# A change to a kernel

A Trainium2 kernel in raw Bass. Each change is traced through the code before it is run; then its result is given, and at the end why.

## The inputs

From the reference program:

~~~python
D_MODEL = 1024
BATCH = 1
SEQ = 512
DEPTH = 1
EPS = 1e-6
D_MIX = D_MODEL
HG_HEADS = 4
HG_DK = 128
HG_DV = 128
HG_WIDTH = HG_HEADS * HG_DV
HG_CHUNK = 64
NSA_HEADS = 8
NSA_KV_GROUPS = 2
NSA_HD = 64
NSA_WIDTH = NSA_HEADS * NSA_HD
NSA_KV = NSA_KV_GROUPS * NSA_HD
CMP_BLOCK = 32
CMP_STRIDE = 16
CMP_HIDDEN = 256
SEL_BLOCK = 64
N_SEL = 16
WINDOW = 512
Q_BLOCK = 128
ROPE_THETA = 10000.0
N_EXPERTS = 64
TOP_K = 8
N_GROUPS = 8
TOPK_GROUPS = 4
EXPERT_HIDDEN = 256
SHARED_HIDDEN = 256
ROUTED_SCALE = 2.5
EXPERT_BLOCK = 128
IN_SPLITS = (HG_WIDTH,) * 4 + (NSA_WIDTH,) + (NSA_KV,) * 6 + (3 * NSA_HEADS,)
IN_COLS = 4 * HG_WIDTH + NSA_WIDTH + 6 * NSA_KV + 3 * NSA_HEADS
DEPTH_2 = 2
HEAD_DIM = 64
N_Q_HEADS = 8
N_KV_HEADS = 2
ATTN_WIDTH = N_Q_HEADS * HEAD_DIM
KV_WIDTH = N_KV_HEADS * HEAD_DIM
LRU_HEADS = 4
LRU_WIDTH = LRU_HEADS * HEAD_DIM
CONV_GROUPS = 4
CONV_WIDTH = CONV_GROUPS * HEAD_DIM
MIX_WIDTH = ATTN_WIDTH + LRU_WIDTH + CONV_WIDTH
WINDOW_2 = 128
def setup_inputs(seed=0):
    out = dict(first_inputs(seed))
    for name, value in second_inputs(seed + 1).items():
        if name != "x":
            out[name + "_2"] = value
    return out
def setup_inputs(seed=0):
    import zlib
    import numpy as np
    out = dict(_drawn_inputs(seed))
    spreads = {}
    factors = {'norm1_g': 2.745,
     'hg_norm_g': 5.719,
     'cmp_pos_k': 8.0,
     'cmp_b1_k': 44.363,
     'cmp_b1_v': 43.662,
     'attn_sinks_2': 3.595,
     'lru_gate_a_b_2': 25.472,
     'lru_gate_x_b_2': 8.0,
     'g_final_2': 8.108,
     'cmp_pos_v': 6.705,
     'norm2_g': 3.924}
    for name, (base, spread) in spreads.items():
        noise = np.random.default_rng([zlib.crc32(name.encode()), seed]).standard_normal(out[name].shape)
        drawn = base * np.exp(spread * noise) if base else spread * noise
        out[name] = __import__('jax').numpy.asarray(drawn.astype(out[name].dtype))
    for name, factor in factors.items():
        out[name] = (out[name] * factor).astype(out[name].dtype)
    return out
~~~

## The kernel

This version passes the check below. Parts that the changes do not touch are left out, as marked.

~~~python
from contextlib import ExitStack, contextmanager
import numpy as np
import concourse.bass as bass
from concourse import mybir
F32 = mybir.dt.float32
F32R = mybir.dt.float32r
I32 = mybir.dt.int32
U32 = mybir.dt.uint32
BF16 = mybir.dt.bfloat16
ACT = mybir.ActivationFunctionType
ALU = mybir.AluOpType
AX = mybir.AxisListType
# ... lines 13 to 20 left out
E, TOPK, GROUPS, TOPG = 64, 8, 8, 4
EH = 256
BLK = 128
NBLK = S * TOPK // BLK + E
ROUTED_SCALE = 2.5
AHEAD = 6
# ... lines 27 to 37 left out
CONST_COLS = [
    ("ident", 128), ("before", 128), ("rot", 128), ("cos", 512), ("sin", 512), ("levels", 8 * 128), ("causal", 128),
    ("cmp_add", 4 * 31), ("cmp_keep", 31), ("lower8", 64), ("experts", E), ("iota", 1), ("slots", BLK), ("pairs", NBLK // 2),
]
def offsets(cols):
    out, at = {}, 0
# ... lines 44 to 56 left out
def in_pairs(eng, n, body, first=0):
    if n // 2 > first:
        with eng.Fori(first, n // 2) as r:
# ... lines 60 to 63 left out
class Modulation:
    CHUNK = 1024
    def __init__(self, k, w, at, row, b, out, wk, slots=2, name=""):
        self.nc, self.w, self.at, self.row, self.b, self.out = k.nc, w, at, row, b, out
        self.slots, self.wk = slots, wk
        self.dots = k.sb(f"mod{name}_dots", [P, KD])
        self.loaded = [k.sem(f"mod{name}_loaded{s}") for s in range(slots)]
        self.summed, self.finished = k.sem(f"mod{name}_rows_summed"), k.sem(f"mod{name}_finished")
    def free(self, dve):
        dve.sem_inc(self.summed, self.slots)
        dve.sem_inc(self.finished, 1)
    def load(self, dma, g, pieces):
        for i in pieces:
            dma.wait_ge(self.summed, KD * g + i + 1)
            dma.dma_start(self.wk[:, i % self.slots, :],
                          self.w[bass.ds(KD * g + (KD * self.at + i), 1)].rearrange("a p k -> (a p) k"))\
                .then_inc(self.loaded[i % self.slots], 16)
    def multiply(self, dve, g, pieces):
        n = self.slots
# ... lines 83 to 89 left out
    def finish(self, dve, g):
        at = KD * self.at
        dve.wait_ge(self.summed, KD * g + KD + self.slots)
        self.nc.vector.tensor_tensor(self.out[:, bass.ds(KD * g + at, KD)], self.dots[:], self.b[:, bass.ds(KD * g + at, KD)], ALU.add)\
            .then_inc(self.finished, 1)
LOG_EXP = "natural_log_exp_and_others"
class Weights:
# ... lines 97 to 104 left out
    def load(self, sp, n, s, src):
# ... lines 106 to 108 left out
        if len(src.shape) == 3:
            dst = dst.rearrange("p (a n) -> p a n", a=src.shape[1])
# ... lines 111 to 201 left out
class ExpertWeights:
# ... lines 203 to 209 left out
    def load_up_half(self, sp, s, e, j):
        sp.dma_start(self.raw[:, s, j].rearrange("p (k n) -> p k n", k=KD // 2),
                     self.t["exp_gu"][bass.ds(e, 1), :, j * KD // 2:(j + 1) * KD // 2, :].rearrange("a p k n -> (a p) k n"))\
# ... lines 213 to 216 left out
    def load_down(self, sp, s, e):
        sp.dma_start(self.raw[:, s, 2].rearrange("p (k n) -> p k n", k=2),
                     self.t["exp_dn"][bass.ds(e, 1)].rearrange("a p k n -> (a p) k n")).then_inc(self.down_in[s], 16)
# ... lines 220 to 233 left out
    def split_down_low(self, engine, eng, r, s, j):
        eng.wait_ge(self.d_high, 4 * r + 2 * s + j + 1)
        eng.wait_ge(self.y_done, 2 * r + s)
        engine.tensor_tensor(self.dn_low[:, j, :], self.down_piece(s, j), self.dn_high[:, j, :].bitcast(F32), ALU.subtract)\
            .then_inc(self.d_low[j], 1)
    def wait_up(self, sp, r, s):
        sp.wait_ge(self.w_low, 4 * r + 2 * s - 2)
    def wait_down(self, sp, r, s):
        for j in range(2):
            sp.wait_ge(self.d_low[j], 2 * r + s - 1)
class Tables:
    def __init__(self, k):
        self.k, self.nc = k, k.nc
        self.vals, self.late = k.sb("vals", [P, TT, 11, E], BF16), k.sb("late", [P, 2, TT, 11], BF16)
        self.sum = k.sb("sum", [P, TT, 11])
        self.block, self.is_here, self.of_block = k.sb("block", [P, TT, E]), k.sb("is_here", [P, TT, E], BF16), k.sb("of_block", [P, TT, 11, E], BF16)
        self.matrix = k.sb("matrix", [P, 2, TT, BLK], BF16)
        self.table = k.sb("table", [P, NBLK + AHEAD, 3])
        self.all, self.ends = k.sb("all", [P, BLK], BF16), k.sb("ends", [P, 9], BF16)
        self.picked, self.at = k.sb("picked", [P, TT, E]), k.sb("at", [P, TT * E + E])
        self.ps = k.psum("table", 1)
        self.here, self.found, self.compared, self.done, self.ready = (
            k.sem(n) for n in ("here", "found", "compared", "table_done", "table_ready"))
    def find_late(self, dve, r, s):
        v, n = self.nc.vector, 2 * r + s
        at = 2 * r + (s - E)
        dve.wait_ge(self.done, n - 1)
        v.tensor_scalar(self.is_here[:], self.block[:], self.k.c("slots")[:, bass.ds(n - 1, 1)], None, ALU.is_equal).then_inc(self.here, 1)
        dve.wait_ge(self.here, 3 * at + 1)
        v.tensor_tensor(self.of_block[:], self.vals[:], self.is_here[:].unsqueeze(2).broadcast_to([P, TT, 11, E]), ALU.mult)\
            .then_inc(self.here, 1)
        dve.wait_ge(self.here, 3 * at + 2)
        v.tensor_reduce(self.sum[:], self.of_block[:], AX.X, ALU.add).then_inc(self.here, 1)
        dve.wait_ge(self.here, 3 * at + 3)
        v.tensor_copy(self.late[:, s], self.sum[:]).then_inc(self.found, 1)
        dve.wait_ge(self.found, at + 1)
    def compare(self, dve, r, s, at):
        n = 2 * r + s
        if not (isinstance(n, int) and n < 2):
            dve.wait_ge(self.done, n - 1)
        shape = [P, TT, BLK]
        self.nc.vector.tensor_tensor(self.matrix[:, s], self.k.c("slots").unsqueeze(1).broadcast_to(shape),
                                     at.unsqueeze(2).broadcast_to(shape), ALU.is_equal).then_inc(self.compared, 1)
    def multiply(self, pe, r, s, vals):
        n = 2 * r + s
        pe.wait_ge(self.compared, n + 1)
        if not (isinstance(n, int) and n < 1):
            pe.wait_ge(self.ready, n)
        out = self.ps[:, 0, 0:9]
        self.nc.tensor.matmul(out, self.all[:], self.ends[:], start=True, stop=False)
        for c in range(TT):
            m = self.nc.tensor.matmul(out, self.matrix[:, s, c, :], vals(c), start=False, stop=c == TT - 1)
        m.then_inc(self.done, 1)
    def read(self, dve, r, s):
        v, n = self.nc.vector, 2 * r + s
        dve.wait_ge(self.done, n + 1)
        v.tensor_reduce(self.table[:, bass.ds(n, 1), :].rearrange("p a q -> p (a q)"),
                        self.ps[:, 0, 0:9].rearrange("p (q i) -> p q i", i=3), AX.X, ALU.add).then_inc(self.ready, 1)
    def index(self, out, n, which):
        return self.nc.gpsimd.tensor_copy(out, self.table[:, bass.ds(n, 1), which:which + 1].rearrange("p a q -> p (a q)"))
    def scale(self, n):
        return self.table[:, bass.ds(n, 1), 2:3].rearrange("p a q -> p (a q)")
class Kernel:
    def __init__(self, nc, t):
        self.nc, self.t = nc, t
        sb = nc.alloc_sbuf_tensor
        self.xT = sb("xT", [P, KD, S], F32)
        self.vec = sb("vec", [P, NVEC], F32)
        self.con = sb("con", [P, NCON], F32)
        self.ones = sb("ones", [P, P], F32)
        self.eps = sb("eps", [P, 1], F32)
# ... lines 305 to 324 left out
    def sb(self, name, shape, dt=F32):
        return self.nc.alloc_sbuf_tensor(self.tag + name, shape, dt)
# ... lines 327 to 331 left out
    def c(self, name):
        lo, hi = CON[name]
        return self.con[:, lo:hi]
# ... lines 335 to 351 left out
    def second_mod(self, at, wk, slots=2, name=""):
        return Modulation(self, self.t["w_mod"], at, self.c_row[:], self.v("b_mod"), self.mod_all[:], wk, slots, name)
    def gated_layer(self, h, sq, shift, gate, w_gu, w_dn, then, beside=None, late=False):
        nc, xT, w = self.nc, self.xT, self.weights
# ... lines 356 to 358 left out
        with self.stage("ffn"):
# ... lines 360 to 379 left out
            with nc.Block() as block:
                @block.sync
                def _(sp):
                    def up(r, s):
                        w.load(sp, 2 * r + s, s, w_gu[bass.ds(2 * r + s, 1)].rearrange("a p k n -> (a p) (k n)"))
                    def down(r, s):
                        w.load(sp, 2 * r + s + FT, s, w_dn[bass.ds(4 * r + 2 * s, 2)].rearrange("a p n -> p a n"))
                    if beside:
# ... lines 388 to 396 left out
                        with sp.Fori(0, rounds) as g:
# ... lines 398 to 403 left out
                def _(pe):
# ... lines 405 to 422 left out
                    def down_piece(r, s, a, n, **flags):
                        x = [t_[:, bass.ds(4 * r + 2 * s + a, 1), :].rearrange("p a t -> p (a t)") for t_ in (hid_high, hid_low)]
# ... lines 425 to 446 left out
                    if late:
                        with pe.Fori(1, HALF - 1) as r:
# ... lines 449 to 460 left out
                    with pe.Fori(1, HALF // 2) as r:
# ... lines 462 to 465 left out
                def ahead(eng, split, finish, first, before_last=None, after_last=None):
# ... lines 467 to 471 left out
                    if before_last:
                        if first < HALF - 1:
                            with eng.Fori(first, HALF - 1) as r:
# ... lines 475 to 478 left out
                    else:
                        with eng.Fori(first, HALF) as r:
                            up(r)
                    with eng.Fori(HALF + 1, ALL // 2) as r:
# ... lines 483 to 488 left out
                    def split(r, s):
                        w.split_high(act, r, s)
# ... lines 491 to 516 left out
                def _(pool):
                    def hidden_high(r, s):
                        pool.wait_ge(hid_done, 2 * r + s + 3)
                        pool.sem_inc(hid_seen, 1)
                        nc.gpsimd.tensor_copy(hid_high[:, bass.ds(2 * r + s, 1), :].rearrange("p a t -> p (a t)"), sg[:, s, :])\
# ... lines 522 to 524 left out
                def _(dve):
                    dve.sem_inc(hid_done, 2)
                    def split(r, s):
                        w.split_low(dve, r, s)
                    def finish(r, s):
# ... lines 530 to 534 left out
                        part = lambda x: x[:, bass.ds(n, 1), :].rearrange("p a t -> p (a t)")
# ... lines 536 to 540 left out
                    if beside:
# ... lines 542 to 551 left out
                        with dve.Fori(0, rounds) as g:
# ... lines 553 to 583 left out
    def first_mixer(self):
        nc, t, xT = self.nc, self.t, self.xT
        with ExitStack() as ctx:
            ctx.enter_context(self.stage("pieces"))
            w = self.weights = Weights(self)
            first_row = self.sb("first_row", [P, D])[:]
            tile = lambda name, shape, dt=F32: ctx.enter_context(nc.sbuf_tensor(name, shape, dt))
# ... lines 591 to 628 left out
            vals = lambda tile, c, lo, n: proj[:, tile, c * P + lo:c * P + lo + n]
            chunks = lambda b: ps[:, 3:7, :].rearrange("p b (c t) -> p (b c) t", t=P)
            at_chunks = at[:].rearrange("p h (c t) -> p (h c) t", t=P)
            level_mask = lambda i: self.c("levels")[:, i * P:(i + 1) * P].rearrange("p (a t) -> p a t", a=1)\
                .broadcast_to([P, HEADS * TT, P])
# ... lines 634 to 668 left out
            FIRST = 4
            ROWS = 7
            row_slots = [flat(proj[:, FIRST + 2 * j:FIRST + 2 * j + 2, :]) for j in range(ROWS)]
            first_w = kk_at[:].rearrange("p (a m) t -> p a (m t)", a=2).rearrange("p a (k n) -> p a k n", k=KD)
            hn = [proj[:, n, :] for n in range(IN_TILES - KD, IN_TILES)]
            first_bank = lambda at_: bank(at_ if at_ < FIRST else at_ % 3)
# ... lines 675 to 680 left out
            with nc.Block() as block:
                @block.sync
                def _(sp):
# ... lines 684 to 733 left out
                    sp.wait_ge(mod_c.summed, KD + mod_c.slots)
# ... lines 735 to 754 left out
                def _(pe):
# ... lines 756 to 761 left out
                    def first_tiles():
# ... lines 763 to 771 left out
                        for k in range(KD):
# ... lines 773 to 775 left out
                            for i in range(FIRST):
# ... lines 777 to 779 left out
                    def project(i, ks=range(KD)):
# ... lines 781 to 783 left out
                        for k in ks:
                            if i == FIRST:
# ... lines 786 to 825 left out
                    def hidden(n, name, pieces):
# ... lines 827 to 877 left out
                    for i in range(FIRST, 9):
# ... lines 879 to 899 left out
                    hidden(0, "hid_k", (8, 9))
# ... lines 901 to 905 left out
                    hidden(1, "hid_v", (11, 12))
# ... lines 907 to 954 left out
                    def multiply(i):
# ... lines 956 to 966 left out
                        for c in range(qt + 1):
                            for g in range(2):
                                m = mm(ps[64 * g:64 * g + 64, 6, to], vals(VS + b - 1, c, 64 * g, 64), pt[:, (2 * c + g) * n:(2 * c + g + 1) * n],
# ... lines 970 to 977 left out
                    def sums_of_chunk(c):
                        out = free(f"sv{c}")
                        for hd in range(HEADS):
                            m = mm(out[:, hd * P:(hd + 1) * P], kend_t[:, c, hd * P:(hd + 1) * P], vals(HI0 + hd, c, 0, P), start=True, stop=True)
                        m.then_inc(misc_done, 1)
                    def recurrent(hd):
                        out = free(f"o{hd}")
                        for c in range(TT):
                            r = slice(c * P, (c + 1) * P)
                            m = mm(out[:, r], vals(HI0 + hd, c, 0, P), at[:, hd, r], start=True, stop=c == 0)
# ... lines 988 to 1048 left out
                def _(act):
                    a = nc.scalar.activation
                    def split(n, tiles=0, outs=0):
                        act.wait_ge(w.loaded[n % 2], 16 * (n // 2 + 1))
                        if tiles:
                            act.wait_ge(tile_done, tiles)
                        if outs:
                            act.wait_ge(out_used, outs)
                        a(w.high[:, n % 2], w.raw[:, n % 2], ACT.Copy).then_inc(w.high_done, 1)
# ... lines 1058 to 1199 left out
                    for i in range(ITEMS + 2):
                        if i >= 4 and i - 4 == last_of[items[i - 4][0]]:
                            out_to_high(items[i - 4][0])
                        if i == 0:
                            act.wait_ge(mod_b.summed, KD + mod_b.slots)
# ... lines 1205 to 1232 left out
                def _(dve):
                    v = nc.vector
                    chain = Chain(dve, chain_s)
                    def split(n):
                        if n - 1 in RAW:
                            dve.wait_ge(w.low_done, n)
                        dve.wait_ge(w.high_done, splits.index(n) + 1)
                        v.tensor_tensor(w.low[:, n % 2], w.raw[:, n % 2], w.high[:, n % 2].bitcast(F32), ALU.subtract)\
                            .then_inc(w.low_done, 1)
# ... lines 1242 to 1247 left out
                    def grow(i):
# ... lines 1249 to 1254 left out
                        v.tensor_tensor(to, to, span[:, :, 0:1].broadcast_to([P, n, m]), ALU.mult)
                        v.tensor_tensor(ko, ko, span[:, :, 1:2].broadcast_to([P, n, m]), ALU.mult)
# ... lines 1257 to 1267 left out
                    def position(n):
                        y = x[:, n].rearrange("p g (c l) -> p g c l", l=16)
                        b = pos[:, n].unsqueeze(1).unsqueeze(1).broadcast_to([P, 2, N_CMP, 16])
                        v.tensor_tensor(y, y, b, ALU.add).then_inc(pos_added, 1)
                    seen = pc[:, :, :, 0:N_CMP]
                    wide = lambda z: z.unsqueeze(3).broadcast_to([P, TT, 8, N_CMP])
                    def compressed_top():
                        dve.wait_ge(pc_zeroed, 1)
                        dve.wait_ge(cmp_scored, 1)
                        mask = self.c("cmp_add").rearrange("p (c k) -> p c k", c=TT).unsqueeze(2).broadcast_to([P, TT, 4, N_CMP])
# ... lines 1278 to 1284 left out
                    def compressed_scale():
# ... lines 1286 to 1290 left out
                        keep = self.c("cmp_keep").unsqueeze(1).broadcast_to([P, 8, N_CMP])
# ... lines 1292 to 1300 left out
                    def low_h(n):
# ... lines 1302 to 1327 left out
                    for n in range(3):
                        low_h(n)
                    split(2)
                    for n in range(3, KD):
                        low_h(n)
# ... lines 1333 to 1422 left out
                    def find_top(i):
# ... lines 1424 to 1427 left out
                        mask = self.c("causal").unsqueeze(1).broadcast_to([P, len(heads), P])
# ... lines 1429 to 1498 left out
    def second_mixer(self, layer, then):
        nc, t, xT, w = self.nc, self.t, self.xT, self.weights
# ... lines 1501 to 1503 left out
        STEPS, FIRST = 2 * TT, IN_TILES_2 - 2 * TT
        gate = self.mod[:, 40:48]
        with ExitStack() as ctx:
            tile = lambda name, shape, dt=F32: ctx.enter_context(nc.sbuf_tensor(f"{name}_{layer}", shape, dt))
            hh, hl = tile("mix_high", [P, KD, S], F32R), tile("mix_low", [P, KD, S], F32R)
            proj = tile("proj2", [P, IN_TILES_2, S])
            vals = proj[:, 3, :].rearrange("p (c f) -> p c f", c=TT)
# ... lines 1511 to 1533 left out
            (conv_done, gate_ps, gated, loga, tanh_done, decay_done, mult_in, rooted, hidden, hid_high, hid_low) = self.sems(
                "conv_done gate_products gated log_a tanh_done decay_done mult_in rooted hidden hid_high hid_low")
# ... lines 1536 to 1542 left out
            with nc.Block() as block:
# ... lines 1544 to 1554 left out
                def _(pe):
# ... lines 1556 to 1604 left out
                    def multiply(i):
# ... lines 1606 to 1611 left out
                        for b in range(blocks(i)):
                            for g in range(2):
                                mm = nc.tensor.matmul(psO[group(g), to], vals[:, lo + b, group(g)], pt[:, b, 2 * g * P:2 * g * P + 2 * P],
# ... lines 1615 to 1629 left out
                    for i in range(6, FIRST):
                        project(i)
                    for i in range(STEPS):
# ... lines 1633 to 1635 left out
                        project(FIRST + i)
# ... lines 1637 to 1673 left out
                def _(act):
                    a = nc.scalar.activation
                    def split(n):
                        if 2 <= n < SLABS + 2:
                            act.wait_ge(tile_done, 2 * n - 2)
                            act.sem_inc(w.used, 1)
                        w.split_high(act, 0, n)
# ... lines 1681 to 1722 left out
                    for i in range(STEPS):
# ... lines 1724 to 1733 left out
                        elif i:
                            evacuate(FIRST + i)
# ... lines 1736 to 1742 left out
                        if i == 5:
                            act.wait_ge(hidden, 1)
# ... lines 1745 to 1749 left out
                    for n in range(2):
                        act.wait_ge(hidden, 2 + n)
# ... lines 1752 to 1760 left out
                def _(dve):
                    v = nc.vector
                    chain = Chain(dve, chain_s)
                    def split(n):
                        w.split_low(dve, 0, n)
# ... lines 1766 to 1778 left out
                    def scale(i):
# ... lines 1780 to 1782 left out
                        v.tensor_tensor(seen(i), seen(i), four(fac, i).unsqueeze(2).broadcast_to([P, 4, blocks(i) * P]), ALU.mult)\
# ... lines 1784 to 1822 left out
                    for i in range(STEPS):
# ... lines 1824 to 1841 left out
                        if i == 4:
                            split(7)
                            dve.wait_ge(evacuated, 10)
                            v.tensor_tensor(flat(th), flat(xc), proj[:, 8:10, :].rearrange("p n t -> p (n t)"), ALU.mult).then_inc(hidden, 1)
# ... lines 1846 to 1857 left out
                    for n in range(2):
                        dve.wait_ge(evacuated, 15 + n)
                        v.tensor_tensor(proj[:, 14 + n, :], proj[:, 14 + n, :], proj[:, 12 + n, :], ALU.mult).then_inc(hidden, 1)
# ... lines 1861 to 1894 left out
    def moe(self, expert_tiles, then):
        nc = self.nc
        with ExitStack() as ctx:
            tile = lambda name, shape, dt=F32: ctx.enter_context(nc.sbuf_tensor(name, shape, dt))
# ... lines 1899 to 1903 left out
            with self.stage("weights"):
                weights, tables = ExpertWeights(self, expert_tiles), Tables(self)
                weights.dn_high = dn_high
# ... lines 1907 to 1910 left out
                self.route(hid, hT, wg, xg, gathered, late_expert, used_pairs, weights, tables)
                self.experts(hid, hT, wg, even, then, xg, gathered, late_expert, block_expert, used_pairs, weights, tables)
    def route(self, hid, hT, wg, xg, gathered, late_expert, used_pairs, weights, tables):
# ... lines 1914 to 1916 left out
        with self.stage("route"):
            xn = self.sb("xn", [P, 4, S])
            rows = weights.raw[:, 1, 0:2].rearrange("p j n -> p (j n)").rearrange("p (c n) -> p c n", c=TT)
# ... lines 1920 to 1930 left out
            (wr_loaded, shared_loaded, xn_ready, h_done, expert_logits, logits_out, token_logits, scored, chain_s, rows_turned, rows_copied,
             rows_stored, picked_s, places, constants, vals_done, up, silu_done, hidden, idx_ready, cleared, kept) = self.sems(
                "wr_loaded shared_loaded xn_ready h_done expert_logits logits_out token_logits scored chain rows_turned rows_copied "
                "rows_stored picked places constants vals_done up silu_done hidden idx_ready cleared kept")
            cut = lambda x: x[:].rearrange("p c e -> p (c e)")
            with nc.Block() as block:
                @block.sync
                def _(sp):
                    sp.dma_start(wr[:], t["router_w"]).then_inc(wr_loaded, 16)
                    sp.dma_start(wg[:], t["sh_gu"]).then_inc(shared_loaded, 16)
                    for j in range(2):
                        weights.load_up_half(sp, 0, 0, j)
# ... lines 1943 to 1945 left out
                    weights.load_down(sp, 0, 0)
                    weights.load_down(sp, 1, 1)
                    sp.wait_ge(rows_stored, 16 * TT)
                    weights.load_up(sp, 1, 1)
                @block.tensor
                def _(pe):
# ... lines 1952 to 1995 left out
                    for n in range(2):
                        tables.multiply(pe, 0, n, lambda c: tables.vals[:, c, 1:10, n])
# ... lines 1998 to 2000 left out
                def _(act):
# ... lines 2002 to 2014 left out
                    for j in range(2):
                        weights.split_high(nc, act, 0, 0, j)
# ... lines 2017 to 2021 left out
                def _(pool):
                    g = nc.gpsimd
                    g.memset(xg[:], 0.0).then_inc(cleared, 1)
                    for q in (1, 4):
                        g.tensor_copy(tables.vals[:, :, q, :], self.c("iota").unsqueeze(2).broadcast_to([P, TT, E]))
                        for c in range(TT):
                            g.memset(tables.vals[:, c, q + 1, :], 128.0 * c - S)
                    g.memset(tables.vals[:, :, 3, :], 0.0)
# ... lines 2030 to 2037 left out
                    for n in range(2):
# ... lines 2039 to 2041 left out
                        self.gather(xg[:, n, :], idx[n]).then_inc(gathered[n], 16)
                @block.vector
                def _(dve):
# ... lines 2045 to 2052 left out
                    bias = self.v("router_bias").unsqueeze(1).broadcast_to([P, TT, E])
# ... lines 2054 to 2059 left out
                    other = gs[:].unsqueeze(2).broadcast_to([P, TT, GROUPS, GROUPS])
                    own = gs[:].unsqueeze(3).broadcast_to([P, TT, GROUPS, GROUPS])
                    lower = self.c("lower8").rearrange("p (a b) -> p a b", a=8).unsqueeze(1).broadcast_to([P, TT, 8, 8])
# ... lines 2063 to 2070 left out
                    chain(v.tensor_tensor(cg(choice), cg(choice),
                                          rank[:].rearrange("p c g -> p (c g)").unsqueeze(2).broadcast_to([P, TT * GROUPS, 8]),
# ... lines 2073 to 2085 left out
                    chain(v.tensor_tensor(tables.vals[:, :, 6, :], rank_at[:], picked512[:], ALU.subtract))
# ... lines 2087 to 2089 left out
                    chain(v.scalar_tensor_tensor(out=w[:], in0=w[:], scalar=ROUTED_SCALE,
                                                 in1=tot[:].unsqueeze(2).broadcast_to([P, TT, E]), op0=ALU.mult, op1=ALU.mult))
                    for i in (7, 8):
                        chain(v.tensor_copy(tables.vals[:, :, i, :], w[:]))
                        chain(v.tensor_tensor(w[:], w[:], tables.vals[:, :, i, :], ALU.subtract))
                    chain(v.tensor_copy(tables.vals[:, :, 9, :], w[:]))
# ... lines 2096 to 2098 left out
                    v.scalar_tensor_tensor(out=tables.vals[:, :, 0, :], in0=at, scalar=1.0, in1=fits[:], op0=ALU.add, op1=ALU.mult)\
                        .then_inc(vals_done, 1)
                    dve.wait_ge(vals_done, 1)
                    for n in range(2):
                        tables.compare(dve, 0, n, tables.vals[:, :, 0, n])
                    for n in range(2):
                        tables.read(dve, 0, n)
                    weights.split_low(nc, dve, 0, 0, 0)
                    dve.wait_ge(up, 2)
                    dve.wait_ge(silu_done, 1)
                    v.tensor_tensor(hid[:, 0, :], sg[:], ps[:, FOUR + 2, :], ALU.mult).then_inc(hidden, 1)
    def gather(self, out, idx):
        return self.nc.gpsimd.indirect_dma_start(out=out, out_offset=None, in_=self.h_rows,
                                                 in_offset=bass.IndirectOffsetOnAxis(ap=idx[:, 0:1], axis=0),
                                                 bounds_check=S - 1, oob_is_err=False)
    def experts(self, hid, hT, wg, even, then, xg, gathered, late_expert, block_expert, used_pairs, weights, tables):
        nc, xT, t, w = self.nc, self.xT, self.t, self.weights
        gate, g = self.mod[:, 40:48], self.v("final_g")
        next_g, next_scale, next_w = then
        R, R_ALWAYS = NBLK // 2, E // 2
        FIRST = R_ALWAYS - AHEAD // 2
        H = KD // 2
        with self.stage("experts"):
            raw = weights.raw
            high, low = weights.high, weights.low
# ... lines 2124 to 2129 left out
            weights.dn_low = self.sb("dn_low", [P, 2, D], F32R)
# ... lines 2131 to 2140 left out
            w_low, y_done = weights.w_low, weights.y_done
# ... lines 2142 to 2165 left out
            def used(eng):
                eng.wait_ge(late_found, 1)
                return eng.value_load(used_pairs[0:1, 0:1], min_val=R_ALWAYS, max_val=R)
            def pipelined(eng, steps, late_steps=None, start=0, between=None, after=None):
                with eng.Fori(start, FIRST) as r:
                    for s in range(2):
                        for ahead, step in steps:
                            step(r + (s + ahead) // 2, (s + ahead) % 2)
                pairs = used(eng)
                def late(r, between=None):
                    for s in range(2):
                        for ahead, step in late_steps or steps:
                            on, q = (s + ahead) // 2, (s + ahead) % 2
                            if on == 0:
                                step(r, q)
                                if s == 1 and between and step is after:
                                    between()
                                    between = None
                            else:
                                with eng.If(r + on < pairs):
                                    step(r + on, q)
                with eng.Fori(FIRST, R_ALWAYS - (1 if between else 0)) as r:
                    late(r)
                if between:
                    late(R_ALWAYS - 1, between)
                with eng.If(pairs > R_ALWAYS):
                    with eng.Fori(R_ALWAYS, R) as r:
                        with eng.If(r < pairs):
                            late(r)
            with nc.Block() as block:
                @block.sync
                def _(sp):
                    def up(r, s, e):
                        weights.wait_up(sp, r, s)
                        weights.load_up(sp, s, e)
                    def down(r, s, e):
                        weights.wait_down(sp, r, s)
                        weights.load_down(sp, s, e)
                    up(1, 0, 2)
                    with sp.Fori(1, R_ALWAYS - 1) as r:
# ... lines 2206 to 2209 left out
                    up(R_ALWAYS - 1, 1, E - 1)
                    down(R_ALWAYS - 1, 0, E - 2)
                    down(R_ALWAYS - 1, 1, E - 1)
                    sp.wait_ge(back, 1)
                    pairs = used(sp)
                    with sp.If(pairs > R_ALWAYS):
                        with sp.Fori(R_ALWAYS, R) as r:
                            with sp.If(r < pairs):
                                e0 = sp.value_load(block_expert[0:1, bass.ds(2 * r, 1)], min_val=0, max_val=E - 1)
                                e1 = sp.value_load(block_expert[0:1, bass.ds(2 * r + 1, 1)], min_val=0, max_val=E - 1)
# ... lines 2220 to 2255 left out
                            rows_there(j)
                            if j == 7:
                                sp.wait_ge(up_done, 2)
                            else:
                                sp.wait_ge(summed, sum_at[j - 3, c])
                            load_row(j, c)
                @block.gpsimd
                def _(pool):
                    nc.gpsimd.memset(eps2[:], EPS * EPS).then_inc(gain_s, 1)
                    def gather(r, s):
                        n = 2 * r + s
                        pool.wait_ge(x_turned, n - 1)
                        pool.wait_ge(tables.ready, n + 1)
                        tables.index(idx[s][:], n, 0).then_inc(idx_ready, 1)
                        pool.wait_ge(idx_ready, n - 1)
                        pool.sem_inc(idx_seen, 1)
                        self.gather(xg[:, s, :], idx[s]).then_inc(gathered[s], 16)
                    def scatter(r, s):
                        n = 2 * r + s
                        if not (isinstance(n, int) and n < 2):
                            pool.wait_ge(stored[s], 16 * r)
                            pool.sem_inc(y_free, 1)
                        tables.index(out_idx[s][:], n, 1).then_inc(out_idx_ready, 1)
                        pool.wait_ge(out_idx_ready, n + 1)
                        pool.wait_ge(y_high, n + 2)
                        pool.sem_inc(y_seen, 1)
# ... lines 2282 to 2301 stand in the diff
                    with pool.If(pairs > R_ALWAYS):
# ... lines 2303 to 2308 stand in the diff
                    for s in range(2):
                        pool.wait_ge(stored[s], 16 * pairs)
                    pool.sem_inc(all_stored, 1)
                @block.tensor
                def _(pe):
                    def turn_x(r, s):
                        n = 2 * r + s
                        pe.wait_ge(gathered[s], 16 * (r + 1))
                        pe.wait_ge(x_low, n + 1)
                        if isinstance(n, int) and n == E + 1:
                            pe.wait_ge(up_silu, 1)
                        for k in range(KD):
                            mm = nc.tensor.transpose(psX[:, k // 4, (k % 4) * P:(k % 4 + 1) * P], xg[:, s, k * P:(k + 1) * P], ident)
                        mm.then_inc(x_turned, 1)
                    def gate_up(r, s):
                        n = 2 * r + s
                        pe.wait_ge(x_low, n + 2)
                        for j in range(2):
                            pe.wait_ge(w_low, 2 * n + j + 1)
                            for k in range(H):
                                c = slice((H * j + k) * P, (H * j + k + 1) * P)
                                mm = self.mm3(psG[:, s, :], (xh[:, s, c], xl[:, s, c]), (high[:, j, k, :], low[:, j, k, :]),
                                              start=j == k == 0, stop=j == 1 and k == H - 1)
                            mm.then_inc(gu_done, 1)
                    def turn_h(r, s):
                        pe.wait_ge(hid_done, 2 * r + s + 1)
                        for k in range(2):
                            mm = nc.tensor.transpose(psH[:, 0, k * P:(k + 1) * P], sg[:, s, k * P:(k + 1) * P], ident)
                        mm.then_inc(h_turned, 1)
                    def down(r, s):
# ... lines 2339 to 2341 left out
                        for k in range(2):
                            pe.wait_ge(weights.d_low[k], n + 1)
                            c = slice(k * P, (k + 1) * P)
                            for half in range(2):
                                o = slice(half * S, (half + 1) * S)
                                mm = self.mm3(psY[:, half, :], (ht[:, 0, c], ht[:, 1, c]), (weights.dn_high[:, k, o], weights.dn_low[:, k, o]),
                                              start=k == 0, stop=k == 1)
                        mm.then_inc(y_done, 1)
                    def table(r, s):
                        tables.multiply(pe, r, s, lambda c: tables.vals[:, c, 1:10, bass.ds(2 * r + s, 1)].rearrange("p q a -> p (q a)"))
# ... lines 2352 to 2370 left out
                    steps = [(0, turn_h), (1, gate_up), (2, turn_x), (0, down)]
# ... lines 2372 to 2376 left out
                    pipelined(pe, steps + [(AHEAD, table)], steps + [(AHEAD, late_table)], start=1, between=lambda: shared_up(0), after=turn_h)
# ... lines 2378 to 2418 left out
                def _(act):
                    act.sem_inc(y_high, 1)
                    def split(r, s, j):
                        n = 2 * r + s
                        if isinstance(n, int) and n == 0:
                            return
                        act.wait_ge(gu_done, 2 * n + j - 1)
                        weights.split_high(nc, act, r, s, j)
# ... lines 2427 to 2433 left out
                    def copy_x(r, s):
# ... lines 2435 to 2442 left out
                    copy_x(0, 0)
                    copy_x(0, 1)
# ... lines 2445 to 2451 left out
                    def split_down(r, s):
                        weights.split_down_high(nc, act, r, s)
                    for s in range(2):
                        split_down(0, s)
# ... lines 2456 to 2458 left out
                        copy_x(1, s)
                        split(1, s, 1)
                        copy_y(0, s)
                    pipelined(act, [(0, split_down), (0, copy_h), (2, lambda r, s: split(r, s, 0)), (1, silu), (2, copy_x),
# ... lines 2463 to 2488 left out
                def _(dve):
# ... lines 2490 to 2499 left out
                        chain(v.scalar_tensor_tensor(out=junk[:], in0=incl[:], scalar=spare[:], in1=self.ones[:, 0:E],
                                                     op0=ALU.is_le, op1=ALU.mult, accum_out=eb[:]))
                        chain(v.tensor_scalar(late_expert[:], eb[:], float(E - 1), None, ALU.min))
                        chain(v.tensor_scalar(half[:], incl[:, E - 1:E], 0.5, float(E // 2), ALU.mult, ALU.add))
                        chain(v.scalar_tensor_tensor(out=rest[:], in0=self.c("pairs"), scalar=half[:], in1=self.ones[:, 0:NBLK // 2],
                                                     op0=ALU.is_lt, op1=ALU.mult, accum_out=eb[:]))
                        chain(v.tensor_copy(used_pairs[:], eb[0:1, :]))
                    def place_late_pairs():
                        chain(v.tensor_scalar(expert_order[:], place, float(BLK), None, ALU.is_ge))
                        for j in range(2, S // BLK):
                            chain(v.scalar_tensor_tensor(out=expert_order[:], in0=place, scalar=float(j * BLK), in1=expert_order[:],
                                                         op0=ALU.is_ge, op1=ALU.add))
                        chain(v.scalar_tensor_tensor(out=place, in0=expert_order[:], scalar=float(-BLK), in1=place, op0=ALU.mult, op1=ALU.add))
                        chain(v.scalar_tensor_tensor(out=tables.vals[:, :, 10, :], in0=place, scalar=1.0, in1=tables.picked[:],
                                                     op0=ALU.add, op1=ALU.mult))
                        chain(v.tensor_scalar(first[:], first[:], float(E - 1), None, ALU.add))
                        chain(v.tensor_tensor(part[:], expert_order[:], first[:].unsqueeze(1).broadcast_to([P, TT, E]), ALU.add))
                        chain(v.scalar_tensor_tensor(out=part[:], in0=expert_order[:], scalar=1.0, in1=part[:], op0=ALU.is_ge, op1=ALU.mult))
                        chain(v.tensor_tensor(tables.block[:], part[:], tables.picked[:], ALU.mult))
                        dve.sem_inc(late_found, 1)
                    def split(r, s, j):
                        weights.split_low(nc, dve, r, s, j)
                    def hidden(r, s):
                        dve.wait_ge(silu_done, 2 * r + s + 1)
                        nc.vector.tensor_tensor(sg[:, s, :], sg[:, s, :], psG[:, s, EH:2 * EH], ALU.mult).then_inc(hid_done, 1)
                    def low_h(r, s):
# ... lines 2526 to 2532 stand in the diff
                        half = lambda x: x[:, s, :].rearrange("p (b n) -> p b n", b=2)
                        nc.vector.tensor_tensor(half(xl), psX[:], half(xh).bitcast(F32), ALU.subtract).then_inc(x_low, 1)
                    def compare(r, s):
                        tables.compare(dve, r, s, tables.vals[:, :, 0, bass.ds(2 * r + s, 1)].rearrange("p c a -> p (c a)"))
                    def compare_late(r, s):
                        tables.find_late(dve, r, s)
                        tables.compare(dve, r, s, tables.late[:, s, :, 10])
# ... lines 2540 to 2546 stand in the diff
                    for n in range(2):
                        compare(1, n)
                    copy_x(0, 1)
                    read(1, 0)
                    find_late_blocks()
                    split(0, 1, 0)
                    hidden(0, 0)
                    read(1, 1)
                    compare(2, 0)
                    split(0, 1, 1)
                    place_late_pairs()
                    for s in range(2):
                        if s == 1:
                            dve.wait_ge(experts_out, 1)
                            v.tensor_copy(block_expert[:], psH[0:1, 0, 0:P]).then_inc(back, 1)
                        split_down(0, s)
                        split(1, s, 0)
                        hidden((s + 1) // 2, (s + 1) % 2)
                        low_h(0, s)
                        copy_x(1, s)
                        read(2 + s, 0)
                        compare(2 + s, 1)
                        split(1, s, 1)
                        read(2 + s, 1)
                        if s == 0:
                            compare(3, 0)
                    pipelined(dve, steps(compare), steps(compare_late), start=1)
                    def add(j, c):
                        if j == 1:
                            dve.wait_ge(row_in[0][c], 16)
                        else:
                            dve.wait_ge(summed, sum_at[j - 1, c])
                        dve.wait_ge(row_in[j][c], 16)
                        v.tensor_tensor(acc[:, c, :], row(0, c) if j == 1 else acc[:, c, :], row(j, c), ALU.add).then_inc(summed, 1)
                    def into_x(c):
                        dve.wait_ge(turned, c + 1)
                        for n in range(KD):
                            o = xT[:, n, cols(c)]
                            v.scalar_tensor_tensor(out=o, in0=out(c, n), scalar=gate[:, n:n + 1], in1=o, op0=ALU.mult, op1=ALU.add)\
                                .then_inc(added, 1)
                    def reduce(c):
                        dve.wait_ge(weighed, KD * (c + 1))
                        v.tensor_reduce(red[:, c, :], sq[:, :, cols(c)].rearrange("p n t -> p t n"), AX.X, ALU.add).then_inc(reduced, 1)
                    v.tensor_tensor(gain[:], g, g, ALU.mult).then_inc(gain_s, 1)
                    dve.wait_ge(gain_s, 2)
                    v.tensor_scalar(gain[:], gain[:], EPS, None, ALU.add).then_inc(gain_s, 1)
                    v.scalar_tensor_tensor(out=self.pre[:], in0=next_scale, scalar=1.0, in1=next_g, op0=ALU.add, op1=ALU.mult)\
                        .then_inc(pre_s, 1)
                    dve.wait_ge(pre_s, 1)
                    v.tensor_tensor(self.pre[:], self.pre[:], g, ALU.mult)
                    for j in range(1, 5):
                        if j == 3:
                            dve.wait_ge(up_done, 2)
                            dve.wait_ge(up_silu, 1)
                            v.tensor_tensor(hid[:, 1, :], hid[:, 1, :], psX[:, 1, :], ALU.mult).then_inc(hidden_done, 1)
                        for c in range(TT):
# ... lines 2603 to 2615 left out
def pair_groups(w):
    k, n = w.shape
    return np.ascontiguousarray(w.reshape(k // P, P, n // 256, 256).transpose(2, 1, 0, 3))
def constants():
# ... lines 2620 to 2651 left out
    put("lower8", np.broadcast_to((g[None, :] < g[:, None]).reshape(1, 64), (P, 64)))
    put("experts", np.broadcast_to(np.arange(E)[None, :], (P, E)))
    put("iota", p[:, None])
    put("slots", np.arange(1, BLK + 1)[None, :])
# ... lines 2656 to 2666 left out
def layout(i):
    i = {k: np.asarray(v) for k, v in i.items()}
    w = i["w_in"][0]
    at = np.cumsum([0, 512, 512, 512, 512, 512, 128, 128, 128, 128, 128, 128, 24])
# ... lines 2671 to 2673 left out
    a = {"xT": np.ascontiguousarray(i["x"][0].T), "w_ada": by_row(i["w_ada"][0]), "w_in": pair_groups(fm),
         "c_row": np.ascontiguousarray(np.broadcast_to(i["c"], (P, D))), "c_row_2": np.ascontiguousarray(np.broadcast_to(i["c_2"], (P, D))),
# ... lines 2676 to 2693 left out
    at = np.cumsum([0, 512, 128, 128, 256, 256, 256, 256, 256])
# ... lines 2695 to 2714 left out
    for row in (i["router_bias"][0], i["attn_sinks_2"].reshape(2, 8)[:, PAIRS_2].reshape(-1)):
        cols.append(np.broadcast_to(row[None, :], (P, row.size)))
# ... lines 2717 to 2720 left out
def build(nc, t):
    k = Kernel(nc, t)
    k.first_mixer()
    with ExitStack() as ctx:
        ctx.enter_context(k.stage("stream"))
        tile = lambda name, shape, dt=F32: nc.sbuf_tensor("expert_" + name, shape, dt)
# ... lines 2727 to 2729 left out
        k.weights = Weights(k)
# ... lines 2731 to 2746 left out
def kernel(**inputs):
# ... lines 2748 to 2751 left out
    t = {name: nc.dram_tensor("in_" + name, a.shape, mybir.dt.from_np(a.dtype), kind="ExternalInput").ap()
# ... lines 2753 to 2757 left out
~~~

## The check

Each version is built for the chip and then run in the instruction-level simulator with its race detector on. The run must end, and the outputs must be finite and agree with the reference within bounds. A version can fail by a data race, a semaphore race, a deadlock, NaN or inf, wrong values, a read of memory that it has not written, or a refusal by the build. The simulator fills memory that was never written with NaN and refuses most reads of bytes that still belong to an earlier tile. The race detector takes semaphore waits and drains, with what follows from them, as order. Queue order serves between TensorE's matmuls and transposes, except in the row-tile case below; on another engine it does not order a compute instruction's write after an earlier compute instruction's read, whatever the distance. It also counts as data races, when nothing orders them, two engines on one PSUM bank and 32-partition quadrant, reads included; two matmuls from different row tiles of one tiling mode into one bank and quadrant; and two Pool instructions in which different Q7 cores both read or both write the same 16 partitions, the cores being counted from each operand's start partition. A wait on an engine's compute instruction covers its earlier compute instructions. Most reads of SBUF or PSUM bytes last written under another tensor's name are refused, padding included.

## Change 1, to the kernel above

~~~diff
--- before.py
+++ after.py
@@ -2282,20 +2282,25 @@
                         nc.gpsimd.indirect_dma_start(out=self.y_rows, out_offset=bass.IndirectOffsetOnAxis(ap=out_idx[s][:, 0:1], axis=0),
                                                      in_=y[:, s, :], in_offset=None, bounds_check=S * TOPK - 1, oob_is_err=False)\
                             .then_inc(stored[s], 16)
+                    def split_down(r, s):
+                        weights.split_down_low(nc.gpsimd, pool, r, s, 1)
                     gather(1, 0)
                     gather(1, 1)
                     pool.wait_ge(late_found, 1)
                     pool.sem_inc(y_free, 2)
                     for s in range(2):
+                        split_down(0, s)
                         gather(2, s)
                         scatter(0, s)
                     with pool.Fori(1, R_ALWAYS - 2) as r:
                         for s in range(2):
+                            split_down(r, s)
                             gather(r + 2, s)
                             scatter(r, s)
                     pairs = used(pool)
                     with pool.Fori(R_ALWAYS - 2, R_ALWAYS) as r:
                         for s in range(2):
+                            split_down(r, s)
                             with pool.If(r + 2 < pairs):
                                 gather(r + 2, s)
                             scatter(r, s)
@@ -2303,6 +2308,7 @@
                         with pool.Fori(R_ALWAYS, R) as r:
                             with pool.If(r < pairs):
                                 for s in range(2):
+                                    split_down(r, s)
                                     with pool.If(r + 2 < pairs):
                                         gather(r + 2, s)
                                     scatter(r, s)
@@ -2526,7 +2532,7 @@
                         dve.wait_ge(h_high, 2 * r + s + 1)
                         nc.vector.tensor_tensor(ht[:, 1, :], psH[:, 0, 0:EH], ht[:, 0, :].bitcast(F32), ALU.subtract).then_inc(h_low, 1)
                     def split_down(r, s):
-                        for j in range(2):
+                        for j in range(1):
                             weights.split_down_low(nc.vector, dve, r, s, j)
                     def copy_x(r, s):
                         dve.wait_ge(x_high, 2 * r + s + 1)
@@ -2540,7 +2546,7 @@
                     def read(r, s):
                         tables.read(dve, r, s)
                     def steps(compare):
-                        return [(0, low_h), (0, split_down), (2, lambda r, s: split(r, s, 0)), (AHEAD, compare), (1, hidden), (2, copy_x),
+                        return [(0, split_down), (0, low_h), (2, lambda r, s: split(r, s, 0)), (AHEAD, compare), (1, hidden), (2, copy_x),
                                 (2, lambda r, s: split(r, s, 1)), (AHEAD, read)]
                     split(0, 0, 1)
                     copy_x(0, 0)
~~~

### Trace

1. The hunks, in order.
 - Pool: a new `split_down(r, s)` calls `split_down_low(nc.gpsimd, pool, r, s, 1)`. It touches `dn_low[:, 1]`, raw piece 1 of slot s, `dn_high[:, 1]`, `d_high`, `y_done` and `d_low[1]`. It is called in the prologue, in the Fori from 1, and in the Fori over the last two always-rounds.
 - Pool, late rounds: the same call.
 - DVE `split_down`: `range(2)` becomes `range(1)`, so only `d_low[0]` remains there.
 - DVE `steps`: `split_down` now comes before `low_h`.

2. Operands. `engine.tensor_tensor(self.dn_low[:, j, :], self.down_piece(s, j), self.dn_high[:, j, :].bitcast(F32), ALU.subtract)` has three SBUF operands. The Trainium skill's PSUM page bars GpSimd only from PSUM. The two inputs and the output cover all partitions, so each Q7 core stays on its own 16. The operation is an elementwise fp32 subtract, as before, so the low parts keep their values.

3. Counts on `d_low[1]`. Pool calls give n=0,1 in the prologue, n=2..59 in the Fori (rounds 1..29), n=60..63 for rounds 30 and 31, then two per round with `r < pairs`. Each n occurs once. PE `down` waits `weights.d_low[k], n + 1`: n=0 needs 1, n=30 needs 31, n=63 needs 64. No other engine increments `d_low[1]` now, since DVE dropped j=1. No mixed increments meet a wait.

4. Are the Pool's inputs ready? It waits `d_high, 4 * r + 2 * s + j + 1`: 2 at n=0, 4 at n=1, 62 at n=30. That is the second ACT high split of that n, and ACT needed the loaded raw data for it. The reading engine changes while the wait value stays. The body of `split_down_high` is left out, but its counts are unchanged.

5. Can the buffers be overwritten early?
 - Raw: `wait_down` checks both `d_low[j]` at n-1. Reloading n=2 into slot 0 needs 1, which is the Pool's n=0 split finished.
 - `dn_low[:, 1]`: the Pool waits `y_done >= n`, so `down(n-1)` has read it; that also orders the Pool's own previous write.
 - `dn_high[:, 1]`: `down(n-1)` waited `d_low[1] >= n`, so an ACT wait for `y_done >= n` or for `d_low[1] >= n` covers the Pool read. ACT must already await PE's reads of that same buffer.

6. Does a cycle form in the Pool prologue? The Pool passes gathers n=2,3, then `late_found`, which DVE raises before its own `split_down(0, 0)`. Pool split n=0 needs `y_done >= 0` and ACT. Then gather n=4 needs `x_turned >= 3` and `ready >= 5`. Split n=1 needs `y_done >= 1`, from `down(0,0)`, whose `d_low[1] >= 1` came before that gather. It closes.

7. A middle trip, n=30. Pool scatter(29) waits `y_high >= 31`, which is ACT's initial 1 plus 30 copies; copy 29 follows `down(29)`. Split(30) needs `y_done >= 30`, already true then. Gather(34) needs `x_turned >= 33`, which is `turn_x(32)`; PE lists it before `down(30)` in the same step. Gather also needs `ready >= 35`, and DVE reads table 34 at step 28. Scatter(30) bumps `y_free` before awaiting `y_high`, so an ACT copy waiting for `y_free` waits on nothing behind itself.

8. The last trips. In rounds 30, 31 and later the split stands outside `pool.If(r + 2 < pairs)`, so a skipped gather does not skip it. Late rounds run under the same `r < pairs` as PE. `all_stored` follows every Pool split in queue order and every scatter completion.

9. Could `down` have relied on `low_h` preceding `split_down`, with `d_low` covering `ht[:, 1]`? In the unchanged DVE prologue `split_down(0, s)` already precedes `low_h(0, s)`, so the `down` wait lines, left out, must await `h_low` independently. The swap adds no dependence.

10. Does the swap delay or expose `psH`? In the pipelined `steps`, `low_h(n)` still precedes `hidden(n+1)`, and `turn_h(n+1)` waits `hid_done >= n+2`, so the DVE read of `psH` is covered there. DVE `split_down(n)` needs ACT's first step of n and `down(n-1)`, neither of which needs `low_h(n)`. No cycle.

11. What does DVE lose with j=1? Only the wait for the second `d_high`. Its later writes to `sg`, `xl` and `matrix` are ordered by `silu_done`, `x_high` and `done`, all untouched.

12. Weighing: the riskiest access is the Pool's write of `dn_low[:, 1]` beside PE's reads, closed by `y_done >= n` before and `d_low[1] >= n + 1` after. No fault found; the residue lies in lines left out. The forecast is a pass.

Verdict before the run: it passes the check (chance of passing: 87 in 100).

### Result

The version passed the check.

## Why change 1 passed

A near version was refused by the build:

~~~text
AssertionError: tensor_tensor on nc.gpsimd: is_equal with in0 dt.float32, in1 dt.bfloat16 and out dt.bfloat16 has no Pool-engine datapath: with a floating-point out the Pool engine runs only pow, or add, subtract and mult on floating-point inputs (neuron-cc: NCC_IBIR766 "the Pool engine only supports pow/add/subtract/mult for float TensorTensor", or NCC_IXCG966 / NCC_IXCG083 when in0 is a 32- or 64-bit integer); use nc.vector.tensor_tensor
  line 1913, in moe: self.experts(hid, hT, wg, even, then, xg, gathered, late_expert, block_expert, used_pairs, weights, tables)
  line 2263, in experts: @block.gpsimd
[cut]
~~~

From that version to this one (the hunks that bear on the fault; 5 others are left out):

~~~diff
--- before.py
+++ after.py
@@ -268,11 +268,10 @@
         v.tensor_copy(self.late[:, s], self.sum[:]).then_inc(self.found, 1)
         dve.wait_ge(self.found, at + 1)
-    def compare(self, dve, r, s, at, engine=None):
+    def compare(self, dve, r, s, at):
         n = 2 * r + s
         if not (isinstance(n, int) and n < 2):
             dve.wait_ge(self.done, n - 1)
-            dve.wait_ge(self.compared, n)
         shape = [P, TT, BLK]
-        (engine or self.nc.vector).tensor_tensor(self.matrix[:, s], self.k.c("slots").unsqueeze(1).broadcast_to(shape),
+        self.nc.vector.tensor_tensor(self.matrix[:, s], self.k.c("slots").unsqueeze(1).broadcast_to(shape),
                                      at.unsqueeze(2).broadcast_to(shape), ALU.is_equal).then_inc(self.compared, 1)
     def multiply(self, pe, r, s, vals):
@@ -2284,4 +2283,6 @@
                                                      in_=y[:, s, :], in_offset=None, bounds_check=S * TOPK - 1, oob_is_err=False)\
                             .then_inc(stored[s], 16)
+                    def split_down(r, s):
+                        weights.split_down_low(nc.gpsimd, pool, r, s, 1)
                     gather(1, 0)
                     gather(1, 1)
@@ -2289,14 +2290,10 @@
                     pool.sem_inc(y_free, 2)
                     for s in range(2):
+                        split_down(0, s)
                         gather(2, s)
                         scatter(0, s)
-                    with pool.Fori(1, FIRST) as r:
+                    with pool.Fori(1, R_ALWAYS - 2) as r:
                         for s in range(2):
-                            n = 2 * r + (s + AHEAD)
-                            tables.compare(pool, r + AHEAD // 2, s, tables.vals[:, :, 0, bass.ds(n, 1)].rearrange("p c a -> p (c a)"), nc.gpsimd)
-                            gather(r + 2, s)
-                            scatter(r, s)
-                    with pool.Fori(FIRST, R_ALWAYS - 2) as r:
-                        for s in range(2):
+                            split_down(r, s)
                             gather(r + 2, s)
                             scatter(r, s)
~~~

The easiest place to break is the move itself. `dn_low[:, 1]` is now written by Pool and read by PE. In `split_down_low`, `eng.wait_ge(self.y_done, 2 * r + s)` holds the write until the previous `down` has read the buffer. PE's `pe.wait_ge(weights.d_low[k], n + 1)` holds the next read until the write is done. The first wait is issued on `eng`, so it moves with the instruction; PE's wait stays where it is, and the semaphore it awaits is still raised by the moved instruction's `.then_inc(self.d_low[j], 1)`. `wait_down` checks both `d_low` semaphores before the raw slot is reloaded.

The operation must also exist on Pool. The near version passed `nc.gpsimd` to `tables.compare`, whose `tensor_tensor` uses `ALU.is_equal` with float32 and bfloat16 inputs and a bfloat16 output. The build refused it, since a `tensor_tensor` with a floating-point output on Pool allows only pow, or add, subtract and mult on floating-point inputs. That rule comes from the message. This version keeps `compare` on `self.nc.vector` and gives Pool only `ALU.subtract`, with `dn_high` bitcast to F32. That form is on the permitted list, and the build accepted it.

The near version stopped at the build, so the synchronisation of its Pool `compare` was not run.

On a chip. No chip run of this version is shown, and a pass in the simulator leaves that open.

The trace in hindsight. The forecast was right. Step 5 decided it, with step 3: `y_done >= n` before the Pool write and `d_low[1] >= n + 1` before PE's read. 

Step 2 is thin: it tested the memory and the partitions but never asked whether Pool has a float subtract, the kind of question on which the near version fell. Step 5 rests on the left-out body of `split_down_high` for the rewrite of `dn_high`, step 9 on the left-out wait lines of `down`, and step 7 partly on the left-out ACT `copy_y`.

The pass settles those doubts for the simulator and its race detector only.

To carry over. When a `tensor_tensor` moves from Vector to Pool, check the ALU operation and the dtypes of inputs and output as well as the memory, then check that its waits and its completion semaphore move with it.
